# A change to a kernel

A Trainium2 kernel in raw Bass. Each change is traced through the code before it is run; then its result is given, and at the end why.

## The inputs

From the reference program:

~~~python
D_MODEL = 1024
BATCH = 1
SEQ = 1024
DEPTH = 1
CHUNK = 64
EPS = 1e-6
D_MIX = D_MODEL
CONV_K = 4
SSD_HEADS = 8
SSD_HEAD_DIM = 64
SSD_DIM = SSD_HEADS * SSD_HEAD_DIM
SSD_GROUPS = 2
SSD_STATE = 128
SSD_CONV_DIM = SSD_DIM + 2 * SSD_GROUPS * SSD_STATE
ATT_HEADS = 4
ATT_KV_HEADS = 2
ATT_HEAD_DIM = 64
ATT_DIM = ATT_HEADS * ATT_HEAD_DIM
ATT_KV_DIM = ATT_KV_HEADS * ATT_HEAD_DIM
WINDOW = 128
WIN_CHUNKS = WINDOW // CHUNK
GDN_HEADS = 4
GDN_HEAD_K = 64
GDN_HEAD_V = 64
GDN_KDIM = GDN_HEADS * GDN_HEAD_K
GDN_DIM = GDN_HEADS * GDN_HEAD_V
GDN_CONV_DIM = 2 * GDN_KDIM + GDN_DIM
FF = ((8 * D_MODEL // 3 + 255) // 256) * 256
IN_SIZES = (ATT_DIM, ATT_KV_DIM, ATT_KV_DIM,
            SSD_DIM, SSD_CONV_DIM, SSD_HEADS,
            GDN_CONV_DIM, GDN_DIM, GDN_HEADS, GDN_HEADS)
IN_COLS = sum(IN_SIZES)
GRID_W = 64
HEAD_DIM = 64
N_Q_HEADS = 8
N_KV_HEADS = 2
GQA_GROUP = N_Q_HEADS // N_KV_HEADS
ATTN_WIDTH = N_Q_HEADS * HEAD_DIM
Q_BLOCK = 128
CHUNK_2 = 128
def setup_inputs(seed=0):
    out = dict(first_inputs(seed))
    for name, value in second_inputs(seed + 1).items():
        if name != "x":
            out[name + "_2"] = value
    return out
def setup_inputs(seed=0):
    import zlib
    import numpy as np
    out = dict(_drawn_inputs(seed))
    spreads = {}
    factors = {'attn_sinks': 64.0,
     'ssd_conv_b': 5.304,
     'gdn_dt_bias': 33.688,
     'gdn_norm_w': 3.557,
     'norm_gain_2': 3.81,
     'q_gain_2': 8.0,
     'k_gain_2': 8.0,
     'ln_v_gain_2': 8.0,
     'ln_v_bias_2': 33.575,
     'b_spatial_2': 8.0,
     'b_merge_2': 8.0,
     'gdn_A_log': 8.0}
    for name, (base, spread) in spreads.items():
        noise = np.random.default_rng([zlib.crc32(name.encode()), seed]).standard_normal(out[name].shape)
        drawn = base * np.exp(spread * noise) if base else spread * noise
        out[name] = __import__('jax').numpy.asarray(drawn.astype(out[name].dtype))
    for name, factor in factors.items():
        out[name] = (out[name] * factor).astype(out[name].dtype)
    return out
~~~

## The kernel

This version passes the check below. Parts that the changes do not touch are left out, as marked.

~~~python
from contextlib import ExitStack
from itertools import islice
import numpy as np
import concourse.bass as bass
from concourse import mybir
F32 = mybir.dt.float32
F32R = mybir.dt.float32r
BF16 = mybir.dt.bfloat16
I32 = mybir.dt.int32
ALU = mybir.AluOpType
ACT = mybir.ActivationFunctionType
AX = mybir.AxisListType.X
P = 128
T = 1024
NT = T // P
D = 1024
KD = D // P
# ... lines 18 to 24 left out
O2_Q, O2_K, O2_V, O2_GA, O2_U, O2_VI, O2_GB, O2_M = 0, 512, 640, 768, 1280, 1792, 2304, 2816
# ... lines 26 to 49 left out
def weight_units():
    ws, units = [], []
    def add(name, kt, row, pieces, kinds):
        ws.append((name, kt, row, pieces))
        for s, kind in enumerate(kinds):
            units.append(dict(w=len(ws) - 1, kt=kt, sub=s, kind=kind))
# ... lines 56 to 75 left out
    def gate(f):
# ... lines 77 to 84 left out
    for _, _, _, _, parts, _ in DOWN:
        for p in PAIRS:
            ws.append(("ffn_w_down", None, p, parts))
# ... lines 88 to 108 stand in the diff
DOWN = (
    ("M4", [(1, 1)], None, SUB, [(1, 0), (0, 0)], [(0, 0, None), (1, 0, None)]),
# ... lines 111 to 133 left out
def schedule(units):
    by = {u["kind"]: n for n, u in enumerate(units)}
# ... lines 136 to 139 left out
    def run(kinds, after=lambda kd: []):
        for kd in kinds:
            if kd not in begun:
                s.append(("unit", by[kd]))
            s.extend([x for d, x in late if d <= 0])
            late[:] = [(d - 1, x) for d, x in late if d > 0] + list(after(kd))
# ... lines 146 to 170 left out
    def at(kind, c, lv=None):
# ... lines 172 to 212 left out
    for m in range(pairs):
        nxt = m + 1 < pairs
        s += [("a2x", (m, 2))] + [("a2v", (m, 0)), ("a2x", (m, 3))] + exps(2 * m + 4) + [("a2v", (m, 1))] + scores(2 * m + 5)
        s += [("a2x", (m + 1, 0))] * nxt + [("a2v", (m, 2))] + [("a2x", (m + 1, 1))] * nxt
# ... lines 217 to 237 stand in the diff
    s += tk("wo2", (1, 2, 1), (1, 3, 1)) + [("final", 1)]
    return s
def products_of(item):
    kind, a = item
    made = {"sa": ["bc0", "bc1"], "rk": ["kT", "qT"], "rj": ["kq0", "kq1"]}
    if kind in made:
# ... lines 244 to 253 left out
def build_program(nc, a, out):
    ws, units = weight_units()
    unit_of = {u["kind"]: n for n, u in enumerate(units)}
# ... lines 257 to 262 left out
    for it in sched:
# ... lines 264 to 267 left out
    for it in sched:
        kind, j = it
# ... lines 270 to 300 left out
        before = sorted({bank_last[b] for b in range(b0, b0 + width) if b in bank_last})
# ... lines 302 to 308 left out
    for x, it in enumerate(sched):
        kind, j = it
        if kind in ("unit", "half"):
# ... lines 312 to 322 left out
    for it in sched:
        kind, j = it
        if kind in ("unit", "half", "tk"):
# ... lines 326 to 347 left out
        jobs.append(dict(key=key, slot=s0, user=user, freed=[jobs[x]["user"] for x in freed]))
# ... lines 349 to 361 left out
    for it in sched:
# ... lines 363 to 394 left out
    for it in sched:
# ... lines 396 to 401 left out
    z_dram = nc.dram_tensor("z_spill", [T, 768], F32).ap()
    x1_dram = nc.dram_tensor("x1_spill", [T, D], F32).ap()
# ... lines 404 to 409 stand in the diff
        def sem(name):
            return ctx.enter_context(nc.semaphore(name))
        def sbuf(name, shape, kb, dt=F32):
            return nc.alloc_sbuf_tensor_at(name, [P] + list(shape), dt, offset=SBUF_BASE + int(kb * 1024), align_bytes=8)
        hT = [sbuf("h_hi", [KD, T], 0, F32R), sbuf("h_lo", [KD, T], 32, F32R)]
# ... lines 415 to 427 left out
        cols = sbuf("cols", [112], 106)
# ... lines 429 to 451 left out
        av = sbuf("av", [1 + NT, P], 189)
# ... lines 453 to 459 left out
        cacc = [sbuf(f"cacc{i}", [T], 200.5 + 4 * i) for i in range(2)]
        zst = sbuf("zst", [2, 4, P], 208.5)
        sm = [sbuf(f"sm{i}", [NT, 16], 212.5 + 0.5 * i) for i in range(6)]
# ... lines 463 to 519 left out
        bsum = [m1, m4, m3, ca]
# ... lines 521 to 525 left out
        aoT = sbuf("aoT", [4, T], 108)
# ... lines 527 to 529 left out
        st2 = [sbuf(f"st2_{i}", [T], 180 + 4 * i) for i in range(2)]
        st2q = [sbuf(f"st2q_{i}", [T], 108 + 4 * i) for i in range(2)]
# ... lines 532 to 537 left out
        qkg = sbuf("qkg", [2, 64], 216.5)
        Pb = [sbuf(f"Pb{i}", [T], 180 + 4 * i) for i in range(4)]
# ... lines 540 to 560 stand in the diff
        fgb = sbuf("fgb", [D], 172)
        G = [ctx.enter_context(nc.psum_tensor(f"gemm{i}", [P, T], F32)) for i in range(2)]
        S = [ctx.enter_context(nc.psum_tensor(f"side{i}", [P, 512], F32)) for i in range(4)]
        con_loaded, rest_loaded, small_loaded = sem("con_loaded"), sem("rest_loaded"), sem("small_loaded")
        x_loaded = [sem(f"x_loaded{i}") for i in range(NT)]
        raw_loaded = [sem(f"raw_loaded{i}") for i in range(4)]
        w_split = sem("w_split")
        pool_hi = sem("pool_hi")
        gemm_done = [sem(f"gemm_done{i}") for i in range(4)]
        gemm_read = [sem(f"gemm_read{i}") for i in range(4)]
        side_done = [sem(f"side_done{i}") for i in range(4)]
        side_read = [sem(f"side_read{i}") for i in range(4)]
        act_step, dve_step = sem("act_step"), sem("dve_step")
        N = {k: sem(k) for k in (
            "init_done", "ss_ready", "diag_ready", "hi_ready", "conv_acc", "conv_act", "sm_abs", "sm_exp", "inv_done", "x_exp",
            "sm_arg", "beta_ready", "da_ready", "eacs_ready", "prep_done", "att_max", "att_exp", "rec_kb",
            "rec_vn", "rec_S", "mix_ssd", "mix_gdn", "gated", "sq_gdn", "kbv_ready", "resid_done", "d_hi", "d_low", "d_sum", "d_used", "d_copied", "w_sum_v", "rope_done", "gb_used",
# ... lines 578 to 589 stand in the diff
                             "out_stored"))
        def gemm_bank(n):
            b0, end = gemm_use[n][:2]
            return G[b0 // 2][:] if end > b0 else G[b0 // 2][:, b0 % 2 * 512:b0 % 2 * 512 + 512]
        def unit_done(eng, n):
            kd = units[n]["kind"] if not isinstance(n, tuple) else (None,)
            if isinstance(n, tuple) and n[0] == "dm":
                _, i, x = n
# ... lines 598 to 643 left out
        def gemm_product(eng, n):
            eng.wait_ge(gemm_done[gemm_use[n][1]], gemm_use[n][2])
        def gemm_consumed(eng, n):
            eng.wait_ge(gemm_read[gemm_use[n][1]], gemm_use[n][2])
# ... lines 648 to 663 left out
        def mul_weight(j):
            if j[0] == "dm":
                w = job_raw(j)[0]
                op = DOWN[j[1]][3]
                return raw_quarter(w, 0), None if op is None else raw_quarter(w, 1), op
            w = units[j[0]]["w"]
# ... lines 670 to 677 stand in the diff
            return [hT[x][:, r, t] for x in range(2)]
        def comb_of(q, k):
            b11, b12, b21, b22 = (hfull[:, k + 4 * i, 512 * t:512 * t + 512] for i in range(2) for t in range(2))
            x, y, op = [(b11, b22, ALU.add), (b21, b11, ALU.subtract), (b12, b22, ALU.subtract), (b21, b22, ALU.add), (b11, b12, ALU.add)][q]
# ... lines 682 to 686 left out
        def comb_low(eng, q, k):
            eng.wait_ge(N["comb_hi"], 4 * (1, 0, 2, 3, 4).index(q) + k + 1)
            _, _, _, x, dst = comb_of(q, k)
# ... lines 690 to 695 stand in the diff
        def weight_sum(eng, ops, step, who, n, begun):
            if n not in sum_of or sum_of[n]["who"] != who or n in begun:
# ... lines 698 to 706 left out
        def weight_low(eng, ops, who, n):
# ... lines 708 to 712 left out
            ops.tensor_tensor(quarter(wlo, slot), x, quarter(whi, slot), ALU.subtract).then_inc(w_split, 1)
# ... lines 714 to 720 left out
        def side_consumed(eng, key):
            p = prod[key]
            eng.wait_ge(side_read[p % 4], p // 4 + 1)
        class Steps:
# ... lines 725 to 731 left out
            def frees(self, ins, key):
                p = prod[key]
                ins.then_inc(side_read[p % 4], 1)
                self.eng.wait_ge(side_read[p % 4], p // 4 + 1)
# ... lines 736 to 740 left out
            def frees_gemm(self, ins, n):
                ins.then_inc(gemm_read[gemm_use[n][1]], 1)
                self.eng.wait_ge(gemm_read[gemm_use[n][1]], gemm_use[n][2])
# ... lines 744 to 746 left out
        def hslice(c):
            return slice(c * P, (c + 1) * P)
# ... lines 749 to 754 left out
        def mix_gain(k):
            c = None if k < 2 else 102 + k if k < 6 else 108
            return None if c is None else cols[:, c:c + 1]
        def over(ap, m):
# ... lines 759 to 765 stand in the diff
            if r is not None and (r, 0) in prod:
                p = prod[r, 1 if (r, 1) in prod else 0]
                eng.wait_ge(side_done[p % 4], p // 4 + 1)
        tok_items = {"convT", "zT", "avT", "viT", "q2T"}
# ... lines 770 to 796 left out
        def _(sp):
            def load_weights(w):
                name, kt, row, pieces = ws[w]
                if w >= 4:
                    sp.wait_ge(w_split, raw_free[w - 4])
                if kt is None:
                    for q, (m, n) in enumerate(pieces):
                        src = a[name][(2 * row + m) * P:(2 * row + m + 1) * P, 512 * n:512 * n + 512]
                        sp.dma_start(raw[w % 4][:, 512 * q:512 * q + 512], src).then_inc(raw_loaded[w % 4], 16)
                    return
                src = a[name].rearrange("(k p) n -> p k n", p=P)
                dst = raw[w % 4][:].rearrange("p (k n) -> p k n", k=kt)
                o = 0
                for c0, width in pieces:
                    sp.dma_start(dst[:, :, o:o + width], src[:, row:row + kt, c0:c0 + width]).then_inc(raw_loaded[w % 4], 16)
                    o += width
            def load_z(c):
                if c >= 2:
                    sp.wait_ge(N["gated"], c - 1)
                else:
                    sp.wait_ge(z_out[0], 16 * 6)
# ... lines 818 to 849 left out
            for w in range(2, len(ws)):
                if w == rec_weight:
# ... lines 852 to 866 left out
                    for i in range(2):
                        src = x_blocks[i].rearrange("(g b) (i n) -> (b i) g n", b=4, i=32)
                        dst = qkv[:, :, P * i:P * i + P].rearrange("p c (h n) -> p c h n", h=4)
# ... lines 870 to 873 left out
                if w in (down0 + 5, down0 + 12):
                    part = int(w == down0 + 12)
                    if part == 0:
                        sp.wait_ge(f_out, 16 * len(spilled))
                    gemm_product(sp, (last_up, 6 if part else 4))
                    for key, n in sorted(spilled.items(), key=lambda x: x[1]):
                        if n // 8 == part:
                            sp.dma_start(f_at[key][:], f_dram[n]).then_inc(f_in[part], 16)
                load_weights(w)
            sp.wait_ge(out_stored, 16 * NT)
        @block.gpsimd
        def _(pool):
            step = Steps(pool, N["pool_step"])
            gp = nc.gpsimd
            begun = set()
            split_hi = [0]
            def split(n):
# ... lines 891 to 904 left out
                hi, lo = whi[slot // 2], wlo[slot // 2]
                gp.tensor_scalar(hi[:], raw[key % 4][:], 1.0, 0.0, ALU.mult, ALU.add).then_inc(pool_hi, 1)
                split_hi[0] += 1
                pool.wait_ge(pool_hi, split_hi[0])
                gp.tensor_tensor(lo[:], raw[key % 4][:], hi[:], ALU.subtract).then_inc(w_split, 1)
# ... lines 910 to 912 left out
            for it in sched:
# ... lines 914 to 922 left out
                elif kind == "dsq" and j != (1, 1):
                    t, h = j
                    pool.wait_ge(gain_loaded, 32)
                    for pair in range(2):
# ... lines 927 to 932 stand in the diff
                        side_consumed(pool, (it, k))
                        step(gp.tensor_tensor(hT[1][:, k, t], hfull[:, k, t], hT[0][:, k, t], ALU.subtract), "low_ready")
# ... lines 935 to 981 left out
        def _(pe):
# ... lines 983 to 990 left out
            def unit(n, halves=(0, 1)):
# ... lines 992 to 1000 left out
                hi = whi[slot // 2][:].rearrange("p (k n) -> p k n", k=kt)
                lo = wlo[slot // 2][:].rearrange("p (k n) -> p k n", k=kt)
# ... lines 1003 to 1016 left out
            def down(i, x):
# ... lines 1018 to 1024 left out
                for c in range(4):
# ... lines 1026 to 1031 left out
                    for y in blocks:
                        f = ring[(ND * i + y) % 4]
                        slot = jobs[job_of["dm", i, y]]["slot"]
                        hi, lo = quarter(whi, slot), quarter(wlo, slot)
# ... lines 1036 to 1044 left out
            def tokens(name, h, j, hf):
# ... lines 1046 to 1049 left out
                hi, lo = (x[slot // 2][:].rearrange("p (k n) -> p k n", k=2) for x in (whi, wlo))
                if h == 0:
# ... lines 1052 to 1054 left out
                    else:
                        pe.wait_ge(N["yT_lo"], 2 * j + 2)
# ... lines 1057 to 1074 left out
            def mul(j):
# ... lines 1076 to 1078 left out
                hi, lo = (quarter(x, slot).rearrange("p (k n) -> p k n", k=4) for x in (whi, wlo))
                o = gemm_bank(j)
# ... lines 1081 to 1087 stand in the diff
                last.then_inc(gemm_done[gemm_use[j][1]], 1)
            def transposed(it, blocks):
# ... lines 1090 to 1374 left out
        def _(act):
# ... lines 1376 to 1382 left out
            def z_store(it, hf):
                j = it[1]
                dst = z_dram[hf * 512:hf * 512 + 512, hslice(j)].rearrange("(c p) n -> p c n", p=P)
                act.dma_start(dst, zst[:, hf]).then_inc(z_out[hf], 16)
# ... lines 1387 to 1391 left out
            def unit(n):
# ... lines 1393 to 1420 left out
                elif kind == "ak":
                    gemm_product(act, n)
                    step(af(akT[0:64, 0, P:], g[0:64, :], ACT.Copy))
                    step.frees_gemm(af(akT[64:P, 1, P:], g[64:P, :], ACT.Copy), n)
                elif kind == "gate":
                    gemm_product(act, n)
# ... lines 1427 to 1445 stand in the diff
                    unit_done(act, u)
# ... lines 1447 to 1455 left out
            def block_hi(n):
# ... lines 1457 to 1464 left out
                x, y, _ = down_blocks(n)
# ... lines 1466 to 1478 left out
            def mul(j):
                n, i = j
                kind, before = units[n]["kind"][0], mul_before[0]
# ... lines 1482 to 1488 stand in the diff
                        x = units[n]["kind"][1] // 2, m, int(t.start > 0)
# ... lines 1490 to 1492 left out
                if i in (0, 1, 3):
                    if before is not None:
# ... lines 1495 to 1500 stand in the diff
                        step.frees_gemm(af(dst, gemm_bank(j), ACT.Copy), j)
                    else:
                        step(af(dst, gemm_bank(j), ACT.Copy), "t_copied")
# ... lines 1504 to 1514 left out
            for it in sched:
# ... lines 1516 to 1526 left out
                elif kind == "comb":
# ... lines 1528 to 1531 left out
                    for k in range(4):
                        if j in (2, 4):
                            act.wait_ge(N["comb_add"], 4 * (j == 4) + k + 1)
                        else:
                            act.wait_ge(N["comb_sum"], 4 * (1, 0, 3).index(j) + k + 1)
                        _, _, _, x, dst = comb_of(j, k)
# ... lines 1538 to 1586 left out
                elif kind == "mx":
                    for k in range(KD):
                        b = side_product(act, (it, k))
                        dst = hT[0][:, k, j * 512:j * 512 + 512]
# ... lines 1591 to 1691 left out
                elif kind == "load":
# ... lines 1693 to 1702 left out
                    elif j in (8, 9):
                        r = j - 8
                        act.wait_ge(N["d_sum"], block_sums.index(ND * (3, 5)[r] + ND - 1) + 1)
# ... lines 1706 to 1724 left out
                    elif j == 3:
                        side_consumed(act, (("a2t", NT - 1), 0))
                        side_product(act, (("a2v", (NT * 4 - 1, 0)), 0))
                        act.dma_start(wsr[:], a["w_spatial_2"].rearrange("g i j -> i g j")).then_inc(ln_loaded, 16)
                        src = a["b_spatial_2"]
                        for h in range(2):
                            act.dma_start(bsp[64 * h:64 * h + 64], bass.AP(src.tensor, src.offset + h * P, [[0, 64], [2 * P, 4], [1, P]])).then_inc(ln_loaded, 16)
                        for i, name in enumerate(("ln_v_gain_2", "ln_v_bias_2")):
                            src = a[name]
                            act.dma_start(lnp[:, i, :], bass.AP(src.tensor, src.offset, [[0, P], [1, 512]])).then_inc(ln_loaded, 16)
# ... lines 1735 to 1740 stand in the diff
                elif kind == "q2B":
                    if j == 4:
                        act.wait_ge(x2_out[0], 16)
                        act.wait_ge(x2_out[1], 16)
                    for n in range(4):
                        t = slice(n % 2 * 512, n % 2 * 512 + 512)
                        b = side_product(act, (it, n))
                        dst = qp[:, 2 * j + n // 2, t] if j < 4 else kp[:, n // 2, 0, t]
                        step(af(dst, b[:], ACT.Copy), "hi_ready")
                elif kind == "v2T":
                    for h in range(2):
                        b = side_product(act, (it, h))
                        dst = vp[:, 4 * h:4 * h + 4].rearrange("p c k (s d) -> p c k s d", s=2)[:, :, :, 0, :]
# ... lines 1754 to 1774 left out
                elif kind == "a2v" and j[1] == 3:
                    key = ("a2v", (j[0], 0)), 0
                    if j[0] >= 2:
                        side_product(act, (("a2o", j[0] - 2), 0))
# ... lines 1779 to 1792 stand in the diff
                        if c % 2 == 0:
# ... lines 1794 to 1801 left out
        def _(dve):
# ... lines 1803 to 1819 left out
            def low(dst, b, hi, key=None, gain=None):
                hi_count[0] += 1
                dve.wait_ge(N["hi_ready"], hi_count[0])
                if gain is None:
                    ins = v.tensor_tensor(dst, b, hi, ALU.subtract)
                else:
                    ins = v.scalar_tensor_tensor(out=dst, in0=b, scalar=gain, in1=hi, op0=ALU.mult, op1=ALU.subtract)
# ... lines 1827 to 1831 left out
            def residual(r, c):
                src, dst = (mo, acc)[r][:, c, :], norm_row(r + 1, c)
# ... lines 1834 to 1840 left out
            def unit(n):
# ... lines 1842 to 1851 left out
                elif kind == "up":
                    gemm_consumed(dve, unit_of["gate", j])
# ... lines 1854 to 1879 stand in the diff
                before = 4 * pairs_before(n)
                def add(dst, x, op, last):
                    ins = v.tensor_tensor(dst, x, b, op)
                    if last:
                        step.frees_gemm(ins, j)
                    else:
                        step(ins)
# ... lines 1887 to 1892 stand in the diff
                        add(sg[m][:, t], x, ALU.add, True)
                        return
                    add(dst, x, ALU.add, True)
                    dve.wait_ge(N["sg_ready"], before + (2, 4, 5, 6).index(i) + 1)
                    x = p, m, int(t.start > 0)
                    f = sg[m][:, t] if x in spilled else f_at[x][:]
# ... lines 1899 to 1904 stand in the diff
                    dve.wait_ge(N["t_copied"], copies[0])
                if i == 1:
                    gemm_consumed(dve, (n, 0))
# ... lines 1908 to 1942 left out
            def block_low(n):
# ... lines 1944 to 1946 left out
                x, y, _ = down_blocks(n)
# ... lines 1948 to 1950 left out
            def down_evict(i, c):
# ... lines 1952 to 1960 left out
                for t, h, op in adds:
                    x = acc[:, 4 * t + c, 512 * h:512 * h + 512]
                    ins = v.tensor_tensor(x, x, b, op)
# ... lines 1964 to 1974 left out
            for it in sched:
# ... lines 1976 to 2003 left out
                elif kind == "csum" and j in (0, 1, 3):
                    for k in range(4):
                        comb_source(dve, j, k)
                        x, y, op, dst, _ = comb_of(j, k)
# ... lines 2008 to 2023 left out
                elif kind == "tk":
                    name, h, x, hf = j
                    part = slice(512 * h, 512 * h + 512)
                    for c in range(4 * hf, 4 * hf + 4) if x == 3 else ():
# ... lines 2028 to 2032 left out
                        else:
                            if (h, c) == (0, 0):
                                dve.wait_ge(x2_in, 32)
                            ins = v.tensor_tensor(ob[:, c, part], b, x2[:, c, part], ALU.add)
# ... lines 2037 to 2158 left out
                elif kind == "ao":
                    b = side_product(dve, (it, 0))
                    for p in range(2):
                        o = atts[:, j, :].rearrange("p (k q d) -> p q k d", k=2, q=2)[:, p]
                        s = b[:, 0:256].rearrange("p (k q d) -> p q k d", k=2, q=2)[:, p]
                        ins = v.tensor_tensor(o, s, widen(aden[:, 2 * p:2 * p + 2], 64), ALU.mult)
# ... lines 2165 to 2315 left out
                elif kind == "a2o":
# ... lines 2317 to 2321 left out
                    step.frees(v.tensor_tensor(h64(ot[:, h * 64:h * 64 + P]), b[:, 0:256].rearrange("p (h n) -> p h n", h=2)[:, :, 0:64],
                                               widen(a2r[:], 64), ALU.mult), (it, 0))
# ... lines 2324 to 2344 stand in the diff
                    row_norms(j, "rs_ready")
# ... lines 2346 to 2365 left out
~~~

## The check

Each version is built for the chip and then run in the instruction-level simulator with its race detector on. The run must end, and the outputs must be finite and agree with the reference within bounds. A version can fail by a data race, a semaphore race, a deadlock, NaN or inf, wrong values, a read of memory that it has not written, or a refusal by the build. The simulator fills memory that was never written with NaN and refuses most reads of bytes that still belong to an earlier tile.

## Change 1, to the kernel above

~~~diff
--- before.py
+++ after.py
@@ -88,21 +88,24 @@
     add("w_in_2", 8, 0, [(O2_K, 128)], [("q2", 4)])
     for j in range(4):
         add("w_in_2", 8, 0, [(O2_Q + 128 * j, 128)], [("q2", j)])
-    add("w_in_2", 8, 0, [(O2_V, 128)], [("v2", 0)])
-    add("w_in_2", 8, 0, [(O2_GA, 128)], [("ga", 0)])
-    for o, kind in ((O2_VI, "vi"), (O2_GA, "ga"), (O2_U, "u2"), (O2_GB, "gb")):
-        for j in range(kind == "ga", 4):
-            add("w_in_2", 8, 0, [(o + 128 * j, 128)], [(kind, j)])
+    def second(kind, j):
+        o = {"v2": O2_V, "ga": O2_GA, "vi": O2_VI, "u2": O2_U, "gb": O2_GB, "sga": O2_M, "sgb": O2_M + 1024}[kind]
+        add("w_in_2", 8, 0, [(o + 128 * j, 128)], [(kind, j)])
+    for kind, j in [("v2", 0), ("ga", 0)] + [("vi", j) for j in range(4)] + [("ga", 1), ("u2", 0), ("u2", 1)]:
+        second(kind, j)
+    for kind, j in MERGED:
+        second(kind, j)
+        second(kind, j + 1)
     for j in range(0, 8, 2):
-        for s in range(2):
-            add("w_in_2", 8, 0, [(O2_M + 128 * (j + s), 128)], [("sga", j + s)])
-        for s in range(2):
-            add("w_in_2", 8, 0, [(O2_M + 1024 + 128 * (j + s), 128)], [("sgb", j + s)])
         add("w_proj_attn_2", 4, 0, [(128 * j, 256)], [("ya", j), ("ya", j + 1)])
         add("w_proj_gmlp_2", 4, 0, [(128 * j, 256)], [("yb", j), ("yb", j + 1)])
     token_major("w_out_2", "wo2")
     return ws, units
 NORMED = (3, 6, 7)
+MERGED = [("u2", 2), ("gb", 0), ("gb", 2), ("ga", 2)] + [(kind, j) for j in (6, 4, 2, 0) for kind in ("sga", "sgb")]
+SIGS = [m for m in MERGED if m[0] in ("sga", "sgb")]
+STORED = 5
+RELOADS = (("sga", 2, 3), ("sga", 4, 0), ("sgb", 4, 1), ("sga", 6, 3), ("sgb", 6, 2))
 EXTRA = {("wo", (1, 2)): 4, ("wo", (1, 3)): 6}
 MUL = (0, 3, 1, 2, 4, 6, 5)
 ADD, SUB = ALU.add, ALU.subtract
@@ -217,21 +220,26 @@
         s += [("a2v", (m, 3))] + exps(2 * m + 5) + scores(2 * m + 6)
         s += [("a2t", m // 4 - 1)] * (m % 4 == 0 and m > 0) + [("a2o", m)]
     s += [("a2t", NT - 1), ("load", 3)]
-    run([("vi", j) for j in range(4)], lambda kd: [(0, ("viT", kd[1]))])
+    for j in range(4):
+        run([("vi", j)], lambda kd: [(0, ("viT", kd[1]))])
+        s += [("c2", j)] * (j < 3)
     run([("ga", 1)], lambda kd: [(0, ("ln", 0))])
-    run([("ga", 2), ("ga", 3)])
-    run([("u2", j) for j in range(4)])
-    run([("gb", 0)], lambda kd: [(0, ("sp", c)) for c in range(4)])
-    run([("gb", 1)], lambda kd: [(0, ("sp", c)) for c in range(4, 8)])
-    run([("gb", 2), ("gb", 3)])
-    s.append(("split4", 0))
+    run([("u2", 0), ("u2", 1)])
+    s += [("sp", 0), ("sp", 1), ("c3", 0), ("sp", 2), ("sp", 3), ("sp", 4), ("c3", 1), ("sp", 5), ("sp", 6), ("sp", 7)]
+    for kd in MERGED:
+        for i in range(7):
+            s += [("mul", (by[kd], i))]
+            if kd == MERGED[-1]:
+                s += [("split4", 0)] * (i == 2) + [("split4", 1)] * (i == 4)
+    s.append(("sig", 0))
     for j in range(0, 8, 2):
-        run([("sga", j), ("sga", j + 1), ("sgb", j), ("sgb", j + 1)])
-        s += [("splity", k) for k in range(6 * (j == 6))]
         run([("ya", j), ("ya", j + 1)])
+        s += [("sig", 1)] * (j == 0) + [("sig", 3)] * (j == 2)
         for x in (j, j + 1):
             run([("yb", x)])
-            s += [("splity", x)] * (j == 6)
+            s += [("splity", x - 1)] * (x > 0)
+        s += [("sig", 2)] * (j == 0) + [("sig", 4)] * (j == 2)
+    s.append(("splity", 7))
     s.append(("load", 4))
     s += tk("wo2", *((h, x, hf) for h, x, hf in ((0, 0, 0), (0, 0, 1), (0, 1, 0), (0, 1, 1), (0, 2, 0), (0, 2, 1), (0, 3, 0), (0, 3, 1))))
     s += tk("wo2", (1, 0, 0), (1, 0, 1), (1, 1, 0), (1, 1, 1), (1, 2, 0), (1, 3, 0)) + [("final", 0)]
@@ -404,6 +412,7 @@
     x2_dram = nc.dram_tensor("x2_spill", [T, D], F32).ap()
     a_blocks = nc.dram_tensor("a_blocks", [NT, 4, 4, 32, 32], F32).ap()
     f_dram = nc.dram_tensor("f_spill", [16, P, 512], F32).ap()
+    sig_dram = nc.dram_tensor("sig_spill", [STORED, P, 2 * T], F32).ap()
     x_blocks = nc.dram_tensor("x_blocks", [2, P, 1024], F32).ap()
     ctx = ExitStack()
     with ctx:
@@ -540,21 +549,25 @@
         PT = [[sbuf(f"PT{i}_{k}", [512], 196 + 4 * i + 2 * k, F32R) for k in range(2)] for i in range(4)]
         ot = sbuf("ot", [512], 212)
         ovt = [sbuf(f"ovt{i}", [256], 214 + i) for i in range(2)]
-        uT = sbuf("uT", [4, T], 124)
-        vv = sbuf("vv", [NT, 512], 140)
-        gaT = sbuf("gaT", [3, T], 156)
+        cmb2 = [[sbuf(f"cmbs{q}_{i}", [4, 512], 124 + 16 * q + 8 * i, F32R) for i in range(2)] for q in range(3)]
+        hF = [sbuf("h_hi_f32", [KD, T], 0), sbuf("h_lo_f32", [KD, T], 32)]
+        vist = [sbuf(f"vist{i}", [T], 188 + 4 * i) for i in range(2)]
+        wt = [sbuf("wt0", [512], 210), sbuf("wt1", [512], 220)]
+        vv = sbuf("vv", [NT, 512], 172)
+        vm = vv[:].rearrange("p c (i n) -> p c i n", i=4)
+        uT = sbuf("uT", [4, T], 188)
         gaT0 = sbuf("gaT0", [T], 218.75)
-        wsr = sbuf("wsr", [8, P], 188)
-        wsT = sbuf("wsT", [8, P], 192)
-        bsp = sbuf("bsp", [4, P], 196)
-        lnp = sbuf("lnp", [2, 512], 198)
-        lsq = sbuf("lsq", [512], 202)
-        gbt = sbuf("gbt", [T], 204)
-        spt = sbuf("spt", [4, P], 208)
-        atT = [sbuf("at_hi", [4, T], 140, F32R), sbuf("at_lo", [4, T], 156, F32R)]
-        gmT = [sbuf("gm_hi", [4, T], 172, F32R), sbuf("gm_lo", [4, T], 188, F32R)]
-        yT = sbuf("yT", [KD, T], 108)
-        sig = [[sbuf(f"sig{i}{k}", [T], 204 + 4 * (2 * i + k)) for k in range(2)] for i in range(2)]
+        gaT1 = sbuf("gaT1", [T], 212)
+        wsr = sbuf("wsr", [8, P], 196)
+        lnp = sbuf("lnp", [2, 512], 200)
+        wsT = sbuf("wsT", [8, P], 204)
+        bsp = sbuf("bsp", [4, P], 208)
+        lsq = sbuf("lsq", [512], 220)
+        quads = [sbuf(f"quad{i}", [2, T], (204, 172, 180, 212)[i]) for i in range(4)]
+        quad_of = {kd: (n - 1) % 3 for n, kd in enumerate(MERGED) if n > 0}
+        atT = [sbuf("at_hi", [4, T], 124, F32R), sbuf("at_lo", [4, T], 108, F32R)]
+        gmT = [sbuf("gm_hi", [4, T], 140, F32R), sbuf("gm_lo", [4, T], 188, F32R)]
+        yt = [sbuf(f"yt{i}", [T], 156 + 4 * i) for i in range(4)]
         ob = sbuf("ob", [NT, D], 108)
         x2 = sbuf("x2", [NT, D], 140)
         sqf = sbuf("sqf", [512], 204)
@@ -578,12 +591,15 @@
             "mean_done", "ln_done", "a2_max", "split_hi", "split_lo", "y_done", "yT_hi", "yT_lo", "final_done",
             "ga_gated", "pt_used", "fold_ready", "tok_sq", "kx_ready", "ed_ready", "o_summed", "sq_ssd",
             "ssd_rs", "gdn_rs", "pool_step", "sq_part", "rs_ready",
+            "c2_w", "c2_s", "c2_hi", "c2_lo", "c3_w", "c3_s", "c3_hi", "c3_lo", "quad_ready", "vm_used",
             "low_ready", "acc_gained", "comb_sum", "comb_add", "comb_hi", "comb_lo", "w_sum", "w_quarter_hi", "t_copied", "sg_ready", "f_made", "tok_used", "ob_sq", "ob_gained")}
         z_out = [sem(f"z_out{i}") for i in range(2)]
         z_in = [sem(f"z_in{i}") for i in range(2)]
         zg_in, a_out, a_in, x_out, x_in = (sem(x) for x in ("zg_in", "a_out", "a_in", "x_out", "x_in"))
         f_out, f_in = sem("f_out"), [sem(f"f_in{i}") for i in range(2)]
         x2_out = [sem(f"x2_out{i}") for i in range(2)]
+        sig_out = [sem(f"sig_out{i}") for i in range(STORED)]
+        sig_in = [sem(f"sig_in{i}") for i in range(len(RELOADS))]
         x1_out, x1_in = sem("x1_out"), [sem(f"x1_in{i}") for i in range(2)]
         res_loaded, gain_loaded, rope_loaded, ln_loaded, x2_in, out_stored = (
             sem(x) for x in ("res_loaded", "gain_loaded", "rope_loaded", "ln_loaded", "x2_in",
@@ -670,8 +686,13 @@
             a11, a12, a21, a22 = (raw_quarter(w + m, k) for m in range(2) for k in range(2))
             return [(a11, a22, ALU.add), (a21, a22, ALU.add), (a11, None, None), (a22, None, None), (a11, a12, ALU.add),
                     (a21, a11, ALU.subtract), (a12, a22, ALU.subtract)][MUL[j[1]]]
-        def mul_operand(i, k):
+        def mul_operand(i, k, second=False):
             p, lo, hi = MUL[i], slice(0, 512), slice(512, 1024)
+            if second and p in (0, 3, 2):
+                return [cmb2[(0, 3, 2).index(p)][x][:, k, :] for x in range(2)]
+            if second and p in (5, 6):
+                r, t = {5: (k, hi), 6: (4 + k, lo)}[p]
+                return [hT[1][:, r, t], hT[0][:, r, t]]
             if p in (0, 3, 2):
                 return [cmb[(0, 3, 2).index(p)][x][:, k, :] for x in range(2)]
             r, t = {1: (k, lo), 4: (4 + k, hi), 5: (k, hi), 6: (4 + k, lo)}[p]
@@ -690,6 +711,30 @@
             return eng.tensor_tensor(dst[1], x, dst[0], ALU.subtract)
         def raw_ready(eng, w):
             eng.wait_ge(raw_loaded[w % 4], 16 * sum(len(ws[x][3]) for x in range(w % 4, w + 1, 4)))
+        first_merged, last_merged = unit_of[MERGED[0]], unit_of[MERGED[-1]]
+        def pair_of(kd, k):
+            b11, b12, b21, b22 = ((k + 4 * i, slice(512 * t, 512 * t + 512)) for i in range(2) for t in range(2))
+            return [(b11, b22, ALU.add), (b21, b11, ALU.subtract), (b12, b22, ALU.subtract), (b21, b22, ALU.add), (b12, b11, ALU.add)][kd]
+        def merged_place(n, i):
+            m, t = mul_part((n, i))
+            kind, j = units[n]["kind"]
+            return uT[:, j + m, t] if kind == "u2" else quads[quad_of[kind, j]][:, m, t]
+        def merged_ready(eng, n, i):
+            eng.wait_ge(N["quad_ready"], 4 * MERGED.index(units[n]["kind"]) + (2, 4, 5, 6).index(i) + 1)
+        def stored_at(kind, j):
+            x = SIGS.index((kind, j - j % 2))
+            return x if x < STORED else None
+        def sig_place(kind, j):
+            for k, j0, q in RELOADS:
+                if (k, j0) == (kind, j - j % 2):
+                    return quads[q][:, j % 2, :]
+            return quads[quad_of[kind, j - j % 2]][:, j % 2, :]
+        def sig_ready(eng, kind, j):
+            for x, (k, j0, q) in enumerate(RELOADS):
+                if (k, j0) == (kind, j - j % 2):
+                    eng.wait_ge(sig_in[x], 16)
+                    return
+            merged_ready(eng, unit_of[kind, j - j % 2], 6)
         def mul_part(j):
             m, t = {2: (1, 0), 4: (0, 1), 5: (0, 0), 6: (1, 1)}[j[1]]
             return m, slice(512 * t, 512 * t + 512)
@@ -759,7 +804,7 @@
             return ap.unsqueeze(1).to_broadcast([P, m, ap.shape[1]])
         def stage_of(kd):
             m = stage_uses[kd][0]
-            bufs = {"conv": cacc, "sm": cacc, "z": cacc, "av": cacc, "q2": st2q, "v2": st2q}.get(kd[0], st2)
+            bufs = {"conv": cacc, "sm": cacc, "z": cacc, "av": cacc, "q2": st2q, "v2": st2q}.get(kd[0], vist)
             return m, bufs[m % 2]
         def stage_free(eng, m):
             r = stage_reader.get(m - 2)
@@ -927,6 +972,20 @@
                         pool.wait_ge(N["sq_part"], 16 + 8 * t + 4 * h + 2 * pair + 2)
                         x = acc[:, 4 * t + 2 * pair:4 * t + 2 * pair + 2, 512 * h:512 * h + 512]
                         step(gp.tensor_tensor(x, x, over(gbc2[:, 512 * h:512 * h + 512], 2), ALU.mult), "acc_gained")
+                elif kind == "c2":
+                    if j == 0:
+                        side_consumed(pool, (("a2t", NT - 1), 0))
+                        pool.wait_ge(N["ga_gated"], 1)
+                    for k in range(4):
+                        (r1, t1), (r2, t2), op = pair_of(j, k)
+                        if 4 * j + k >= 2:
+                            pool.wait_ge(N["c2_s"], 4 * j + k - 1)
+                        step(gp.tensor_tensor(wt[k % 2][:], hF[1][:, r1, t1], hF[1][:, r2, t2], op), "c2_w")
+                elif kind == "c3":
+                    gemm_product(pool, unit_of["u2", 1])
+                    for k in range(4):
+                        (r1, t1), (r2, t2), op = pair_of(3 + j, k)
+                        step(gp.tensor_tensor(hF[1][:, r1, t1], hF[1][:, r1, t1], hF[1][:, r2, t2], op), "c3_w")
                 elif kind == "norm" and j[0] == 1:
                     t = slice(512 * j[1], 512 * j[1] + 512)
                     for k in range(KD):
@@ -1081,7 +1140,11 @@
                 for k in range(4):
                     if j[0] == unit_of["gate", 2] and MUL[j[1]] not in (1, 4):
                         pe.wait_ge(N["comb_lo"], {3: 1, 0: 5, 2: 9, 6: 13, 5: 17}[MUL[j[1]]] + k)
-                    b = mul_operand(j[1], k)
+                    if j[0] == first_merged and MUL[j[1]] in (0, 3, 2):
+                        pe.wait_ge(N["c2_lo"], {0: 1, 3: 5, 2: 9}[MUL[j[1]]] + k)
+                    if j[0] == first_merged and MUL[j[1]] in (6, 5):
+                        pe.wait_ge(N["c3_lo"], {6: 1, 5: 5}[MUL[j[1]]] + k)
+                    b = mul_operand(j[1], k, units[j[0]]["kind"] in MERGED)
                     mm(o, hi[:, k, :], b[0], start=k == 0, stop=False)
                     mm(o, hi[:, k, :], b[1], start=False, stop=False)
                     last = mm(o, lo[:, k, :], b[0], start=False, stop=k == 3)
@@ -1427,19 +1490,8 @@
                     step.frees_gemm(af(sg[j % 2][:], g[:], ACT.Silu), n)
                 elif kind in ("ga", "u2"):
                     gemm_product(act, n)
-                    dst = uT[:, j, :] if kind == "u2" else gaT[:, j - 1, :] if j else gaT0[:]
+                    dst = uT[:, j, :] if kind == "u2" else gaT1[:] if j else gaT0[:]
                     step.frees_gemm(af(dst, g[:], ACT.Silu if kind == "ga" else ACT.Gelu_apprx_tanh), n)
-                elif kind == "gb":
-                    gemm_product(act, n)
-                    if j > 0:
-                        act.wait_ge(N["gb_used"], j)
-                    step.frees_gemm(af(gbt[:], g[:], ACT.Silu), n)
-                elif kind in ("sga", "sgb"):
-                    gemm_product(act, n)
-                    i = 0 if kind == "sga" else 1
-                    if j >= 2:
-                        act.wait_ge(N["y_done"], j - 1)
-                    step.frees_gemm(af(sig[i][j % 2][:], g[:], ACT.Sigmoid, bias=cols[:, 88 + 8 * i + j:89 + 8 * i + j]), n)
             def hi_of_quarter(n):
                 key, slot = jobs[n]["key"], jobs[n]["slot"]
                 for u in jobs[n]["freed"]:
@@ -1482,7 +1534,19 @@
                 def final(i):
                     m, t = mul_part((n, i))
                     count = 4 * pairs_before(n) + (2, 4, 5, 6).index(i) + 1
-                    if kind == "gate":
+                    if units[n]["kind"] in MERGED:
+                        j = units[n]["kind"][1]
+                        x = merged_place(n, i)
+                        gemm_consumed(act, (n, i))
+                        if kind in ("sga", "sgb"):
+                            c = 88 + 8 * (kind == "sgb") + j + m
+                            step(af(x, x, ACT.Sigmoid, bias=cols[:, c:c + 1]), "quad_ready")
+                            if i == 6 and stored_at(kind, j) is not None:
+                                y = stored_at(kind, j)
+                                act.dma_start(sig_dram[y], quads[quad_of[kind, j]][:].rearrange("p m n -> p (m n)")).then_inc(sig_out[y], 16)
+                        else:
+                            step(af(x, x, ACT.Gelu_apprx_tanh if kind == "u2" else ACT.Silu), "quad_ready")
+                    elif kind == "gate":
                         gemm_consumed(act, (n, i))
                         step(af(sg[m][:, t], sg[m][:, t], ACT.Silu), "sg_ready")
                     else:
@@ -1495,6 +1559,8 @@
                         gemm_consumed(act, (before, 4 if i == 3 else 2))
                     else:
                         act.wait_ge(N["comb_lo"], 12)
+                    if n == first_merged:
+                        act.wait_ge(N["c2_lo"], 12)
                     gemm_product(act, j)
                     dst = {0: m1, 1: m4, 3: m3}[i][:]
                     if i == 0:
@@ -1735,6 +1801,7 @@
                     elif j == 4:
                         gemm_consumed(act, unit_of["yb", 7])
                         gemm_consumed(act, unit_of["yb", 6])
+                        act.wait_ge(N["yT_lo"], 8)
                         act.dma_start(x2[:], x2_dram.rearrange("(c p) n -> p c n", p=P)).then_inc(x2_in, 16)
                         src = a["final_gain_2"]
                         act.dma_start(fgb[:], bass.AP(src.tensor, src.offset, [[0, P], [1, D]])).then_inc(x2_in, 16)
@@ -1779,14 +1846,41 @@
                     b = side_product(act, key)
                     step.frees(af(ovt[j[0] % 2][:], b[:, 0:256], ACT.Copy), key)
                 elif kind == "split4":
-                    act.wait_ge(N["ga_gated"], 4)
-                    act.wait_ge(N["gb_used"], 4)
-                    for k in range(8):
-                        step(af((atT if k < 4 else gmT)[0][:, k % 4, :], (aoT if k < 4 else uT)[:, k % 4, :], ACT.Copy), "split_hi")
+                    if j == 0:
+                        gemm_product(act, (last_merged, 0))
+                        act.wait_ge(N["ga_gated"], 6)
+                    else:
+                        gemm_product(act, (last_merged, 1))
+                        act.wait_ge(N["gb_used"], 8)
+                    for k in range(4):
+                        step(af((gmT if j else atT)[0][:, k, :], (uT if j else aoT)[:, k, :], ACT.Copy), "split_hi")
                 elif kind == "splity":
-                    gemm_product(act, unit_of["sgb", 7])
+                    if j == 0:
+                        gemm_product(act, (last_merged, 6))
                     act.wait_ge(N["y_done"], j + 1)
-                    step(af(hT[0][:, j, :], yT[:, j, :], ACT.Copy), "yT_hi")
+                    step(af(hT[0][:, j, :], yt[j % 4][:], ACT.Copy), "yT_hi")
+                elif kind == "c2":
+                    if j == 0:
+                        side_consumed(act, (("a2t", NT - 1), 0))
+                    for k in range(4):
+                        act.wait_ge(N["c2_s"], 4 * j + k + 1)
+                        step(af(cmb2[j][0][:, k, :], bsum[k][:], ACT.Copy), "c2_hi")
+                elif kind == "c3":
+                    for k in range(4):
+                        (r1, t1), _, _ = pair_of(3 + j, k)
+                        act.wait_ge(N["c3_s"], 4 * j + k + 1)
+                        step(af(hT[1][:, r1, t1], hF[0][:, r1, t1], ACT.Copy), "c3_hi")
+                elif kind == "sig":
+                    k, j0, q = RELOADS[j]
+                    y = stored_at(k, j0)
+                    if j == 0:
+                        gemm_consumed(act, (last_merged, 6))
+                    elif j in (1, 3):
+                        gemm_consumed(act, unit_of["ya", 1 if j == 1 else 3])
+                    else:
+                        act.wait_ge(N["y_done"], 2 if j == 2 else 4)
+                    act.wait_ge(sig_out[y], 16)
+                    act.dma_start(quads[q][:].rearrange("p m n -> p (m n)"), sig_dram[y]).then_inc(sig_in[j], 16)
                 elif kind == "final":
                     act.wait_ge(N["rs_ready"], j + 1)
                     for c in range(4 * j, 4 * j + 4):
@@ -1854,26 +1948,54 @@
                     gemm_product(dve, n)
                     dve.wait_ge(x1_out, 32)
                     step.frees_gemm(v.tensor_tensor(f0[:, j, :], sg[j][:], g[:], ALU.mult), n)
-                elif kind == "ga" and j > 0:
-                    if j == 1:
-                        gemm_consumed(dve, unit_of["ga", 0])
-                        step(v.tensor_tensor(aoT[:, 0, :], aoT[:, 0, :], gaT0[:], ALU.mult), "ga_gated")
+                elif kind == "ga" and j == 1:
                     gemm_consumed(dve, n)
-                    step(v.tensor_tensor(aoT[:, j, :], aoT[:, j, :], gaT[:, j - 1, :], ALU.mult), "ga_gated")
-                elif kind == "gb":
-                    gemm_consumed(dve, n)
-                    gemm_consumed(dve, unit_of["u2", j])
-                    step(v.tensor_tensor(uT[:, j, :], uT[:, j, :], gbt[:], ALU.mult), "gb_used")
+                    step(v.tensor_tensor(aoT[:, 1, :], aoT[:, 1, :], gaT1[:], ALU.mult), "ga_gated")
                 elif kind == "ya":
-                    gemm_consumed(dve, unit_of["sga", j])
+                    sig_ready(dve, "sga", j)
                     gemm_product(dve, n)
-                    step.frees_gemm(v.tensor_tensor(yT[:, j, :], sig[0][j % 2][:], g[:], ALU.mult), n)
+                    if j >= 4:
+                        dve.wait_ge(N["yT_hi"], j - 3)
+                    step.frees_gemm(v.tensor_tensor(yt[j % 4][:], sig_place("sga", j), g[:], ALU.mult), n)
                 elif kind == "yb":
-                    gemm_consumed(dve, unit_of["sgb", j])
+                    sig_ready(dve, "sgb", j)
                     gemm_product(dve, n)
-                    step.frees_gemm(v.tensor_tensor(sig[1][j % 2][:], sig[1][j % 2][:], g[:], ALU.mult), n)
-                    step(v.tensor_tensor(yT[:, j, :], yT[:, j, :], sig[1][j % 2][:], ALU.add), "y_done")
+                    x = sig_place("sgb", j)
+                    step.frees_gemm(v.tensor_tensor(x, x, g[:], ALU.mult), n)
+                    step(v.tensor_tensor(yt[j % 4][:], yt[j % 4][:], x, ALU.add), "y_done")
             copies = [0]
+            def gated_by(n, i):
+                kind, j = units[n]["kind"]
+                m, t = mul_part((n, i))
+                merged_ready(dve, n, i)
+                dst = (aoT if kind == "ga" else uT)[:, j + m, t]
+                step(v.tensor_tensor(dst, dst, merged_place(n, i), ALU.mult), "ga_gated" if kind == "ga" else "gb_used")
+            def mixed(q, t):
+                if q < 2:
+                    gemm_consumed(dve, unit_of["u2", q])
+                else:
+                    merged_ready(dve, unit_of["u2", 2], 6)
+                x = uT[:, q, 512 * t:512 * t + 512].rearrange("p (c n) -> p c n", c=4)
+                step(v.tensor_tensor(x, x, vm[:, 4 * t:4 * t + 4, q, :], ALU.mult), "vm_used")
+            def gates(n, i):
+                x = MERGED.index(units[n]["kind"])
+                if x == 1:
+                    if i < 5:
+                        mixed(i - 1, 0)
+                        mixed(i - 1, 1)
+                    if i == 5:
+                        gated_by(n, 2)
+                    if i == 6:
+                        gated_by(n, 4)
+                elif x <= 4:
+                    if i == 1:
+                        gated_by(unit_of[MERGED[x - 1]], 5)
+                    if i == 2:
+                        gated_by(unit_of[MERGED[x - 1]], 6)
+                    if i == 4 and x < 4:
+                        gated_by(n, 2)
+                    if i == 6 and x < 4:
+                        gated_by(n, 4)
             def mul(j):
                 n, i = j
                 kind, b = units[n]["kind"][0], gemm_bank(j)
@@ -1887,6 +2009,13 @@
                 def final(dst, x):
                     m, t = mul_part(j)
                     p = units[n]["kind"][1] // 2
+                    if units[n]["kind"] in MERGED:
+                        if i == 2 and units[n]["kind"] in SIGS:
+                            y = SIGS.index(units[n]["kind"])
+                            if y >= 3:
+                                dve.wait_ge(sig_out[y - 3], 16)
+                        add(merged_place(n, i), x, ALU.add, True)
+                        return
                     if kind == "gate":
                         if i == 2 and spills_before(p):
                             dve.wait_ge(f_out, 16 * spills_before(p))
@@ -1899,6 +2028,8 @@
                     step(v.tensor_tensor(f, sg[m][:, t], dst, ALU.mult), "f_made")
                 if i == 0:
                     return
+                if units[n]["kind"] in MERGED[1:]:
+                    gates(n, i)
                 gemm_product(dve, j)
                 if i in (1, 3):
                     copies[0] += 1
@@ -2324,21 +2455,42 @@
                 elif kind == "a2t":
                     b = side_product(dve, (it, 0))
                     step.frees(v.tensor_copy(aoT[:, :, hslice(j)], b[:].rearrange("p (i n) -> p i n", i=4)), (it, 0))
+                elif kind == "load" and j == 3:
+                    gemm_consumed(dve, unit_of["ga", 0])
+                    step(v.tensor_tensor(aoT[:, 0, :], aoT[:, 0, :], gaT0[:], ALU.mult), "ga_gated")
+                elif kind == "c2":
+                    for k in range(5):
+                        if k < 4:
+                            (r1, t1), (r2, t2), op = pair_of(j, k)
+                            step(v.tensor_tensor(bsum[k][:], hF[0][:, r1, t1], hF[0][:, r2, t2], op))
+                            dve.wait_ge(N["c2_w"], 4 * j + k + 1)
+                            step(v.tensor_tensor(bsum[k][:], bsum[k][:], wt[k % 2][:], ALU.add), "c2_s")
+                        if k > 0:
+                            dve.wait_ge(N["c2_hi"], 4 * j + k)
+                            step(v.tensor_tensor(cmb2[j][1][:, k - 1, :], bsum[k - 1][:], cmb2[j][0][:, k - 1, :], ALU.subtract), "c2_lo")
+                elif kind == "c3":
+                    gemm_product(dve, unit_of["u2", 1])
+                    for k in range(5):
+                        if k < 4:
+                            (r1, t1), (r2, t2), op = pair_of(3 + j, k)
+                            step(v.tensor_tensor(hF[0][:, r1, t1], hF[0][:, r1, t1], hF[0][:, r2, t2], op))
+                            dve.wait_ge(N["c3_w"], 4 * j + k + 1)
+                            step(v.tensor_tensor(hF[0][:, r1, t1], hF[0][:, r1, t1], hF[1][:, r1, t1], ALU.add), "c3_s")
+                        if k > 0:
+                            (r1, t1), _, _ = pair_of(3 + j, k - 1)
+                            dve.wait_ge(N["c3_hi"], 4 * j + k)
+                            step(v.tensor_tensor(hT[0][:, r1, t1], hF[0][:, r1, t1], hT[1][:, r1, t1], ALU.subtract), "c3_lo")
                 elif kind == "sp":
-                    if j == 0:
-                        for q in range(4):
-                            gemm_consumed(dve, unit_of["u2", q])
                     b = side_product(dve, (it, 0))
-                    step.frees(v.tensor_tensor(spt[:], b[:].rearrange("p (i n) -> p i n", i=4), bsp[:], ALU.add), (it, 0))
-                    step(v.tensor_tensor(uT[:, :, hslice(j)], uT[:, :, hslice(j)], spt[:], ALU.mult))
+                    step.frees(v.tensor_tensor(vm[:, j], b[:].rearrange("p (i n) -> p i n", i=4), bsp[:], ALU.add), (it, 0))
                 elif kind == "split4":
-                    for k in range(8):
-                        dve.wait_ge(N["split_hi"], k + 1)
-                        d = atT if k < 4 else gmT
-                        step(v.tensor_tensor(d[1][:, k % 4, :], (aoT if k < 4 else uT)[:, k % 4, :], d[0][:, k % 4, :], ALU.subtract), "split_lo")
+                    for k in range(4):
+                        dve.wait_ge(N["split_hi"], 4 * j + k + 1)
+                        d = gmT if j else atT
+                        step(v.tensor_tensor(d[1][:, k, :], (uT if j else aoT)[:, k, :], d[0][:, k, :], ALU.subtract), "split_lo")
                 elif kind == "splity":
                     dve.wait_ge(N["yT_hi"], j + 1)
-                    step(v.tensor_tensor(hT[1][:, j, :], yT[:, j, :], hT[0][:, j, :], ALU.subtract), "yT_lo")
+                    step(v.tensor_tensor(hT[1][:, j, :], yt[j % 4][:], hT[0][:, j, :], ALU.subtract), "yT_lo")
                 elif kind == "final":
                     for c in range(4 * j, 4 * j + 4):
                         dve.wait_ge(N["ob_sq"], 8 + c + 1)
~~~

### Trace

1. Inventory, in the diff's order.
- Units: `second()` creates the w_in_2 weights; MERGED lists eight-column-block pairs; SIGS, STORED, RELOADS are new.
- Schedule: c2, c3, mul for MERGED, split4 0/1, sig 0..4, and splity moved.
- DRAM: `sig_dram`. SBUF: cmb2, hF, vist, wt, vv, vm, uT, gaT1, wsr, lnp, wsT, bsp, lsq, quads, atT, gmT, yt placed anew.
- Semaphores: c2_*, c3_*, quad_ready, vm_used, sig_out, sig_in.
- Helpers: mul_operand, pair_of, merged_place, sig_place, sig_ready; stage_of defaults to vist.
- Pool: c2, c3. PE: c2_lo/c3_lo waits. ACT: merged finals, stores, split4, splity, c2, c3, sig. DVE: gates, mixed, ya/yb, c2, c3, sp, splits.

2. Is the algebra the old one? MUL is (0,3,1,2,4,6,5). The weights are a11+a22, a22, a21+a22, a11, a11+a12, a12-a22, a21-a11. They need b11+b22, b21-b11, b11, b12-b22, b22, b21+b22, b11+b12. `pair_of` 0, 1, 2 give the first, second and fourth, and cmb2 is indexed by `(0, 3, 2).index(p)`, so they match. `pair_of(3)` lands on (4+k, lo), which p=6 reads; `pair_of(4)` lands on (k, hi), which p=5 reads. p=1 and p=4 fall through to (k, lo) and (4+k, hi), which c3 never writes.

3. c3 swaps hi and low. Pool writes hF[1][r1], and DVE adds into hF[0][r1], waits `c3_w`, adds the low part and posts `c3_s`. ACT then writes hT[1] as the hi part; DVE waits `c3_hi` and writes hT[0] as the low part. `mul_operand` returns `[hT[1][:, r, t], hT[0][:, r, t]]`, in that order. Could a matmul still read the old h? Pool and DVE both wait `gemm_product(..., unit_of["u2", 1])`, the last plain unit on h, and matmuls complete in program order. Pool's c2 reads of the low half come earlier on Pool's own stepped stream.

4. c2 counts. For Pool g=4j+k, slot g%2 needs g-2 consumed, so c2_s of g-1; the wait is exactly that. At g=2 it is 1, at g=11 it is 10. DVE reuses bsum[k] for j+1 after its own c2_lo, which follows c2_hi 4j+k+1. PE waits 1+k, 5+k, 9+k for p 0, 3, 2, which are j=0, 1, 2. ACT's first m1 write has `act.wait_ge(N["c2_lo"], 12)`. The counts agree.

5. wt1 (220..222) lies within gaT0 (218.75..222.75). Is gaT0 free? DVE multiplies by it at `("load", 3)`, and Pool waits `ga_gated` 1 before c2 0. wt0 (210..212) lies on PT3_1; Pool waits for a2t 7 to be consumed, and PE's use of PT precedes that. lsq shares wt1, but ln follows c2 2, whose sums ACT and DVE both passed.

6. The attention leftovers. vist (188..196), wsr, lnp and bsp cover Pb and PT. ACT waits at load 3 for a2t 7, and vi units follow on ACT. cmb2 (124..172) is written by DVE after its own a2t, and by ACT after `side_consumed`. gaT1 (212..216) covers ot and ovt, dead by then. The offsets of m1, m4, m3 and ca are left out, so their overlap with gaT1 cannot be formed. Even at 212..220, bsum 0 and 1 are fully read before c2_s 12, and sp 4 on PE waits on DVE's sp 0, which is after the gaT1 read.

7. uT (188..204) covers vist, wsr and lnp. ACT writes uT 0 and 1 after the u2 products, behind viT 3 on PE. u2 2 goes to 196..204 by DVE after ln and sp. The ln body is left out, so which engine reads lnp last is unseen.

8. sp in place: DVE writes vm[:, j] over vv[:, j, :] after the side product j. This is right if PE's sp j reads only chunk j; that line is left out, but the mixing is 128 tokens wide and the earlier form applied it per `hslice(j)`. vm is used by `mixed` at gb0 i=1..4, for q=0..3. q=2 waits `merged_ready(u2 2, 6)`. quads 1 (172..180) is first written at gb2, quads 2 (180..188) at ga2, both later on DVE. quads 0 (204..212) covers wsT and bsp, finished with sp 7, and is written at gb0 i=2.

9. Gate totals. gb0 gives parts 2, 4 at i=5, 6 and parts 5, 6 at gb2 i=1, 2. gb2 gives 2, 4 at i=4, 6 and the rest at ga2. That makes gb_used 8. ga_gated is 1+1+4=6, finished at sga6 i=2. split4 waits for 6 and 8. Does DVE waiting on ACT make a cycle? `gated_by(n, 4)` at i=6 needs ACT's final 4, which needs DVE's i=4 already issued. Where ACT calls `final` is left out, though the gate/up path has the same dependency direction. quad_ready numbering runs 4*index + 1..4 in the order 2, 4, 5, 6.

10. Quads rotation. sga6→0, sgb6→1, sga4→2, sgb4→0, sga2→1, sgb2→2, sga0→0, sgb0→1. The first five are stored after the fourth quarter's step. DVE before SIGS y≥3 waits `sig_out[y - 3]`: y=3 overwrites y=0, y=7 overwrites y=4. For y=0..2 the previous tenants were read by DVE's own gates, which had waited for ACT.

11. Reloads. sga2→3 after the last product is consumed; sga4→0 after ya 1; sgb4→1 after y_done 2; sga6→3 after ya 3; sgb6→2 after y_done 4. Each waits its `sig_out` at 16 and has its own sig_in, so the DRAM round trip is ordered. Consumers wait `sig_in` through `sig_ready`. y_done rather than gemm_consumed covers the add that reads the quad after the PSUM release.

12. Splits. atT hi (124..140) replaces the p=0 operand after `(last_merged, 0)`; gmT hi (140..156) replaces p=3 after `(last_merged, 1)`. The low parts lie exactly over aoT and uT, same shape, subtracted in place on DVE after split_hi. yt (156..172) replaces p=2 and is written after ya products.

13. yt ring. ya 4 waits yT_hi 1 and ya 7 waits 4. splity 3 comes after yb 4, before ya 6, so no cycle. DVE's own splity reads precede each reuse: splity 0 follows yb 1, ya 4 later. hT writes begin after `(last_merged, 6)`. Load 4 puts x2 over 140..172 and fgb over quads 1; `yT_lo` 8 covers yt and the final quad reads.

14. Space and legality. The highest end stays 222.75 KiB offset, that of gaT0. Pool's new operands are all SBUF. Sigmoid bias columns are 88+8i+j+m as before. New semaphores number 20 if sig_out and sig_in give ten, with 256 per core as the Trainium skill overview states.

15. Weighing: every printed wait matches the buffer it guards. The riskiest new access is the in-place c3 rewrite of h, closed by `gemm_product(dve, unit_of["u2", 1])` with Pool's twin. The remaining doubt is the unseen sp, ln and bsum placement. The forecast is a pass.

Verdict before the run: it passes the check (chance of passing: 83 in 100).

### Result

The version read memory that it had not written, or went out of bounds.

~~~text
RuntimeError: Attempt to read data for sbuf tensor h_hi_f32_288 (id: 245) accessed memory that's potentially conflicting with
  - h_hi_49 (line 422, 
~~~

## Trying a fix

The message refuses a read through `h_hi_f32` (id 245) because its bytes still belong to `h_hi_49`; the text is cut after `(line 422, `. The change adds `hF` as separate tensors at offsets 0 and 32, exactly over `hT`. The normalised h was written through `hT`; nothing writes through `hF` before c2. DVE's c2 nevertheless begins by reading two `hF[0]` blocks. Pool's c2 reads `hF[1]` in the same way, and the first operation on each side of c3 reads still-original blocks through `hF`. A repair must read those original blocks under `hT`. This repair still writes the c3 sums through F32 `hF`, because an F32R destination would likely round them before the split. Later c3 reads of finished `hF` sums already match their writer.

~~~diff
--- before.py
+++ after.py
@@ -981,10 +981,10 @@
                         if 4 * j + k >= 2:
                             pool.wait_ge(N["c2_s"], 4 * j + k - 1)
-                        step(gp.tensor_tensor(wt[k % 2][:], hF[1][:, r1, t1], hF[1][:, r2, t2], op), "c2_w")
+                        step(gp.tensor_tensor(wt[k % 2][:], hT[1][:, r1, t1], hT[1][:, r2, t2], op), "c2_w")
                 elif kind == "c3":
                     gemm_product(pool, unit_of["u2", 1])
                     for k in range(4):
                         (r1, t1), (r2, t2), op = pair_of(3 + j, k)
-                        step(gp.tensor_tensor(hF[1][:, r1, t1], hF[1][:, r1, t1], hF[1][:, r2, t2], op), "c3_w")
+                        step(gp.tensor_tensor(hF[1][:, r1, t1], hT[1][:, r1, t1], hT[1][:, r2, t2], op), "c3_w")
                 elif kind == "norm" and j[0] == 1:
                     t = slice(512 * j[1], 512 * j[1] + 512)
@@ -2463,5 +2463,5 @@
                         if k < 4:
                             (r1, t1), (r2, t2), op = pair_of(j, k)
-                            step(v.tensor_tensor(bsum[k][:], hF[0][:, r1, t1], hF[0][:, r2, t2], op))
+                            step(v.tensor_tensor(bsum[k][:], hT[0][:, r1, t1], hT[0][:, r2, t2], op))
                             dve.wait_ge(N["c2_w"], 4 * j + k + 1)
                             step(v.tensor_tensor(bsum[k][:], bsum[k][:], wt[k % 2][:], ALU.add), "c2_s")
@@ -2474,5 +2474,5 @@
                         if k < 4:
                             (r1, t1), (r2, t2), op = pair_of(3 + j, k)
-                            step(v.tensor_tensor(hF[0][:, r1, t1], hF[0][:, r1, t1], hF[0][:, r2, t2], op))
+                            step(v.tensor_tensor(hF[0][:, r1, t1], hT[0][:, r1, t1], hT[0][:, r2, t2], op))
                             dve.wait_ge(N["c3_w"], 4 * j + k + 1)
                             step(v.tensor_tensor(hF[0][:, r1, t1], hF[0][:, r1, t1], hF[1][:, r1, t1], ALU.add), "c3_s")
~~~

Every c2 and first c3 read now names the tensor that wrote the bytes, while c3 sums pass through `hF` and return to `hT` before PE reads them. The second block of each c3 pair is never rewritten by c3. Printed code already feeds `hT` to `tensor_tensor` as an input. No count or space changes. The risks are F32R as both inputs, the change of tensor within one in-place instruction, and a fault hidden later in the change; a pass is more likely than not. Chance of passing: 72 in 100.

The patched version passed the check.

The run confirms that reading h through `hT` satisfies the check, with c3's sums still written through `hF`; the patched version was not run on a chip. The patch only quiets the check: addresses, operations and waits are the same as before, and only the tensor named for those reads changes, with its dtype, F32R in place of F32. It gives up no overlap and no part of the change. That an F32R destination would round the sums was a guess, which the run did not test. No hunk was tested alone.

## Why change 1 failed

The check's own rule decides the case: most reads of bytes that still belong to an earlier tile are refused under another tile's name, even when the address is right and the waits order the read. The `hF` tensors are second allocations, not views, so they do not inherit what was written to `hT`. Before the change, the printed code had no `hF`: its reads of these bytes named `hT`.

On a chip an operand is one start address plus steps, as the Trainium skill's page on SBUF says, so this read would return h as intended: only the checker objects to it.

The trace in hindsight. Step 1 listed hF among SBUF "placed anew", and no later step asked who writes `h_hi_f32` before c2 reads it. Step 3 discussed `hF[0]` and `hT[0]` as one buffer under two names. Step 4 checked only the c2 counts. Step 15 wrongly named the in-place c3 rewrite as the riskiest new access and left its remaining doubt on unseen lines, while two printed declarations at offset 0 and a printed c2 read showed the fault. The patched version keeps that in-place rewrite and passes.

One other slip: step 1 said that MERGED lists "eight-column-block pairs", but it has twelve entries, each a pair of 128-column blocks. Steps 4, 10 and 14 hold in the points recounted: the reuse of `bsum[k]`, the store after the fourth quarter, and the 20 new semaphores.

To carry over. When a change adds a second allocation over the bytes of a live tensor, find who writes under the new name before the first read; if nobody does, this simulator refuses most such reads, however well the semaphores order them.
